# A change to a kernel

A Trainium2 kernel in raw Bass. Each change is traced through the code before it is run; then its result is given, and at the end why.

## The inputs

From the reference program:

~~~python
D_MODEL = 1024
BATCH = 1
SEQ = 256
DEPTH = 1
CHUNK = 64
MIX_W = D_MODEL
POOL_W = MIX_W // 2
CONV_W = MIX_W - POOL_W
POOL_WINDOWS = (2, 4, 8, 16)
N_POOL_GROUPS = len(POOL_WINDOWS)
POOL_GROUP_W = POOL_W // N_POOL_GROUPS
N_CONV_GROUPS = 4
CONV_K = 3
IN_PROJ_W = POOL_W + 3 * CONV_W
MEM_LEN = 256
N_XHEADS = 4
XHEAD_DIM = D_MODEL // N_XHEADS
N_EXPERTS = 32
TOP_K = 4
D_FF = D_MODEL
SWIGLU_LIMIT = 7.0
SWIGLU_ALPHA = 1.702
EXPERT_BLOCK = 256
RMS_EPS = 1e-5
kernel_name = "hybrid_pool_conv_xattn_moe_encoder"
_drawn_inputs = setup_inputs
def setup_inputs(seed: int = 0) -> dict:
    key = jax.random.key(seed)
    ks = jax.random.split(key, 24)
    f32 = jnp.float32
    nrm = lambda k, shape, scale: jax.random.normal(k, shape, f32) * scale
    gain = lambda k, shape: 1.0 + 0.05 * jax.random.normal(k, shape, f32)
    L = DEPTH
    return {
        "x": jax.random.normal(ks[0], (BATCH, SEQ, D_MODEL), f32),
        "mem": jax.random.normal(ks[1], (BATCH, MEM_LEN, D_MODEL), f32),
        "g_mix": gain(ks[2], (L, D_MODEL)),
        "w_in": nrm(ks[3], (L, D_MODEL, IN_PROJ_W), D_MODEL ** -0.5),
        "w_pool": nrm(ks[4], (L, N_POOL_GROUPS, POOL_GROUP_W, POOL_GROUP_W), POOL_GROUP_W ** -0.5),
        "pool_scale": 1.0 + 0.1 * jax.random.normal(ks[5], (L, POOL_W), f32),
        "conv_w": nrm(ks[6], (L, CONV_K, CONV_W), CONV_K ** -0.5),
        "w_out": nrm(ks[7], (L, MIX_W, D_MODEL), MIX_W ** -0.5),
        "g_xattn": gain(ks[8], (L, D_MODEL)),
        "g_mem": gain(ks[9], (L, D_MODEL)),
        "w_q": nrm(ks[10], (L, D_MODEL, D_MODEL), D_MODEL ** -0.5),
        "w_k": nrm(ks[11], (L, D_MODEL, D_MODEL), D_MODEL ** -0.5),
        "w_v": nrm(ks[12], (L, D_MODEL, D_MODEL), D_MODEL ** -0.5),
        "w_o": nrm(ks[13], (L, D_MODEL, D_MODEL), D_MODEL ** -0.5),
        "g_moe": gain(ks[14], (L, D_MODEL)),
        "w_router": nrm(ks[15], (L, D_MODEL, N_EXPERTS), D_MODEL ** -0.5),
        "b_router": nrm(ks[16], (L, N_EXPERTS), 0.01),
        "w_gate_up": nrm(ks[17], (L, N_EXPERTS, D_MODEL, 2 * D_FF), D_MODEL ** -0.5),
        "b_gate_up": nrm(ks[18], (L, N_EXPERTS, 2 * D_FF), 0.01),
        "w_down": nrm(ks[19], (L, N_EXPERTS, D_FF, D_MODEL), D_FF ** -0.5),
        "b_down": nrm(ks[20], (L, N_EXPERTS, D_MODEL), 0.01),
        "g_final": gain(ks[21], (D_MODEL,)),
    }
def setup_inputs(seed=0):
    import zlib
    import numpy as np
    out = dict(_drawn_inputs(seed))
    spreads = {}
    factors = {'g_xattn': 3.219,
     'g_mem': 4.112,
     'b_gate_up': 35.745,
     'b_down': 40.721,
     'g_moe': 2.812,
     'b_router': 7.214}
    for name, (base, spread) in spreads.items():
        noise = np.random.default_rng([zlib.crc32(name.encode()), seed]).standard_normal(out[name].shape)
        drawn = base * np.exp(spread * noise) if base else spread * noise
        out[name] = __import__('jax').numpy.asarray(drawn.astype(out[name].dtype))
    for name, factor in factors.items():
        out[name] = (out[name] * factor).astype(out[name].dtype)
    return out
~~~

## The kernel

This version passes the check below. Parts that the changes do not touch are left out, as marked.

~~~python
from contextlib import ExitStack
import numpy as np
import concourse.bass as bass
from concourse import mybir
# ... lines 5 to 10 stand in the diff
P = 128
D = 1024
KC = D // P
SEQ = 256
TC = SEQ // P
HALF = 512
GROUPS = 4
WINDOWS = (2, 4, 8, 16)
PAD = max(WINDOWS)
CONV_K = 3
# ... lines 21 to 26 stand in the diff
LIMIT = 7.0
ALPHA = 1.702
EPS = 1e-5
FAR = 1e30
RING = 16
FRONT_RING = 10
CHUNK = 2048
UNROLL = 4
PER_EXPERT = 12
BODY = UNROLL * PER_EXPERT
W_IN_ORDER = (0, 1, 4, 6, 2, 5, 7, 3)
FRONT = 8 + 5 * 4
SLOT_ORDER = (10, 8, 9, 13, 0, 1, 2, 3, 14, 15, 4, 5, 12, 6, 7, 11)
EXTRA = 2
HI_BUFS, LO_BUFS = 4, 2
ROW_MIX, ROW_XATTN, ROW_MEM, ROW_MOE, ROW_POOL, ROW_CONV = 0, 8, 16, 24, 32, 36
N_ROWS = 48
A_USES = ["u0", "u1", "C0", "v0", "B0", "C1", "pool0", "v1", "pool1", "B1", "k0", "k1", "k2", "k3",
          "q0", "q1", "s0", "q2", "s1", "q3", "s2", "s3", "o0", "o1", "o2", "o3", "logits"]
T_USES = [["mem0", "mem2", "x0", "x2", "scale", "h0", "h2", "P0", "P2", "g0", "g2"],
          ["vec", "mem1", "mem3", "x1", "x3", "h1", "h3", "P1", "P3", "g1", "g3"]]
HI_ORDER = [f"{name}{i}" for name in ("mem", "x", "h", "o") for i in range(4)]
def a_use(name):
    return A_USES.index(name)
def t_use(name):
    b = 0 if name in T_USES[0] else 1
    return b, T_USES[b].index(name) + 1
def program(nc, x, mem, g_mix, w_in, w_pool, pool_scale, conv_w, w_out, g_xattn, g_mem, w_q, w_k,
            w_v, w_o, g_moe, w_router, b_router, w_gate_up, b_gate_up, w_down, b_down, g_final, out):
    with ExitStack() as ctx:
        def sb(name, shape, dt=F32):
            return ctx.enter_context(nc.sbuf_tensor(name, shape, dt))
        def sem(name):
            return ctx.enter_context(nc.semaphore(name))
        base = (nc.sbuf_base + 63) // 64 * 64
        sb("arena", [P, (RING + 8) * CHUNK + 1552])
        def at(name, unit, shape, dt=F32, skip=0):
            return nc.alloc_sbuf_tensor_at(name, shape, dt, offset=base + 4 * (int(unit * CHUNK) + skip))
        ring = at("ring", 0, [P, RING, CHUNK])
        mn_hi, mn_lo = at("mn_hi", 12, [P, KC, SEQ], F32R), at("mn_lo", 13, [P, KC, SEQ], F32R)
        mix_hi, mix_lo = at("mix_hi", 14, [P, KC, SEQ], F32R), at("mix_lo", 15, [P, KC, SEQ], F32R)
        mem_squares = at("mem_squares", 14, [P, TC, D])
        probsT = at("probsT", 12, [P, HEADS, TC, SEQ])
        qT = at("qT", 14, [P, KC, SEQ])
        probs = at("probs", 15, [P, TC, HEADS, SEQ])
        x_squares = at("x_squares", 17, [P, TC, D])
        h_rows = at("h_rows", 16, [P, TC, D])
        n_rows = at("n_rows", 17, [P, TC, D])
        hn_hi, hn_lo = at("hn_hi", 18, [P, KC, SEQ], F32R), at("hn_lo", 19, [P, KC, SEQ], F32R)
        gT = at("gT", 18, [P, KC, SEQ])
        mem_rows, kT = at("mem_rows", 20, [P, TC, D]), at("kT", 20, [P, KC, SEQ])
        u_pad = at("u_pad", 10, [P, GROUPS, PAD + SEQ])
        win = [at(f"win{i}", 10, [P, PAD + SEQ], skip=(GROUPS + i) * (PAD + SEQ)) for i in range(2)]
        early = at("early", 10, [P, PAD], skip=(GROUPS + 2) * (PAD + SEQ))
        v_rows = at("v_rows", 21, [P, TC, D])
        w_hi = [at(f"w_hi{i}", unit, [P, CHUNK // 2], F32R) for i, unit in enumerate((22, 22.5, 11, 11.5))]
        w_lo = [at(f"w_lo{i}", 23 + 0.5 * i, [P, CHUNK // 2], F32R) for i in range(LO_BUFS)]
        c_buf = at("c_buf", 24, [P, 2, SEQ])
        z_pad = at("z_pad", 24, [P, 2, 2 + SEQ], skip=512)
        z_acc = at("z_acc", 24, [P, SEQ], skip=1032)
        mem_scale = at("mem_scale", 24, [P, SEQ], skip=1032 + SEQ)
        xg_sb = at("xg_sb", 19, [P, HALF])
        xT = [at(f"xT{i}", 19, [P, HALF], skip=HALF * (1 + i)) for i in range(2)]
# ... lines 90 to 105 stand in the diff
        vec_rows = sb("vec_rows", [N_ROWS, P])
        vec = sb("vec", [P, N_ROWS])
        wp_sb = sb("wp_sb", [P, GROUPS, P])
        wr_sb = sb("wr_sb", [P, KC, E])
        br_sb = sb("br_sb", [P, E])
        stat = sb("stat", [P, 5, 4, TC])
        eps = sb("eps", [P, 1])
        warm = sb("warm", [P, 1])
        smax = sb("smax", [P, 4, HEADS, TC])
        lg = sb("lg", [P, TC, E + 8])
        top = sb("top", [P, TC, 8])
        marked = sb("marked", [P, TC, E + 8])
        mask = sb("mask", [P, TC, E])
        ex = sb("ex", [P, TC, E])
        small = sb("small", [P, 3, TC])
        gate = sb("gate", [P, TC, E + 1])
        place = sb("place", [P, TC, E + 1])
        cnt_i = sb("cnt_i", [1, E], I32)
        most_f = sb("most_f", [1, 1])
        most_i = sb("most_i", [1, 1], I32)
        ps = ctx.enter_context(nc.psum_tensor("ps", [P, 8, HALF], F32))
        bank_row = (2, 3, 4, 5)
        bank_t = (6, 7)
        bank_xg, bank_y = 2, 3
        slot_full = [sem(f"slot_full{i}") for i in range(RING)]
# ... lines 131 to 144 stand in the diff
        squares, root, scaled = sem("squares"), sem("root"), sem("scaled")
        mixed = sem("mixed")
        pooled = sem("pooled")
        z_used = sem("z_used")
        h_added = sem("h_added")
        neg_max, exps, probs_ok = sem("neg_max"), sem("exps"), sem("probs_ok")
        route_neg, route_exp, masked = sem("route_neg"), sem("route_exp"), sem("masked")
        rstd_ok = sem("rstd_ok")
        warmed = sem("warmed")
        ranked, counted, routed = sem("ranked"), sem("counted"), sem("routed")
        link = sem("link")
        step_link = sem("step_link")
        onehot_ok, sel_ok, selg_ok = sem("onehot_ok"), sem("sel_ok"), sem("selg_ok")
        xg_full, xg_ok, xT_full, xT_ok = sem("xg_full"), sem("xg_ok"), sem("xT_full"), sem("xT_ok")
        gT_full, g_ok = sem("gT_full"), sem("g_ok")
        glu_ok, sig_ok, act_ok = sem("glu_ok"), sem("sig_ok"), sem("act_ok")
        aT_full, aT_ok, y_ok = sem("aT_full"), sem("aT_ok"), sem("y_ok")
        sc_full, sc_added = sem("sc_full"), sem("sc_added")
        end_squares, end_link, stored = sem("end_squares"), sem("end_link"), sem("stored")
        end_root, end_out = sem("end_root"), sem("end_out")
        block = ctx.enter_context(nc.Block())
        def columns(w, c):
            return w[0].rearrange("(k p) n -> p k n", p=P)[:, :, 256 * c:256 * (c + 1)]
        def rows(w, c):
            return w[0, 256 * c:256 * (c + 1), :].rearrange("(a p) n -> p a n", p=P)
# ... lines 170 to 198 left out
        def a_complete(eng, name):
# ... lines 200 to 203 left out
            return ps[:, a_use(name) % 2, :], a_free[a_use(name) % 2]
# ... lines 205 to 210 left out
        def expert_source(e, c):
            if c < 8:
                return w_gate_up[0, bass.ds(e, 1), P * c:P * (c + 1), :].rearrange("o p n -> p (o n)")
            return w_down[0, bass.ds(e, 1), 256 * (c - 8):256 * (c - 7), :].rearrange("o (a p) n -> p (o a) n", p=P)
# ... lines 215 to 219 left out
        def more_rounds(eng, most, body):
            k_reg = eng.alloc_register(f"rounds_{eng.engine.name}")
            eng.reg_mov(k_reg, 0)
            with eng.If(most > CAP):
                for b in range(1, ROUNDS):
                    with eng.Fori(0, E) as e:
                        with eng.If(eng.value_load(cnt_i[0:1, bass.ds(e, 1)], min_val=0, max_val=SEQ) > CAP * b):
                            k = eng.snap(k_reg, min_val=0, max_val=SEQ * TOP_K // CAP)
                            body(b, e, k)
                            eng.reg_add(k_reg, k_reg, 1)
            return eng.snap(k_reg, min_val=0, max_val=SEQ * TOP_K // CAP)
        @block.sync
        def _(sp):
            for c in range(TC):
                sp.dma_start(mem_rows[:, c, :], mem[0, P * c:P * (c + 1), :]).then_inc(mem_in[c], 16)
            rows_of = [(ROW_MIX, g_mix[0].rearrange("(c p) -> c p", p=P)),
                       (ROW_XATTN, g_xattn[0].rearrange("(c p) -> c p", p=P)),
                       (ROW_MEM, g_mem[0].rearrange("(c p) -> c p", p=P)),
                       (ROW_MOE, g_moe[0].rearrange("(c p) -> c p", p=P)),
                       (ROW_POOL, pool_scale[0].rearrange("(c p) -> c p", p=P)),
                       (ROW_CONV, conv_w[0].rearrange("k (c p) -> (k c) p", p=P))]
            for r, src in rows_of:
                sp.dma_start(vec_rows[r:r + src.shape[0], :], src).then_inc(vec_in, 16)
            for q, (_, src) in enumerate(front):
                if q == 2:
                    for c in range(TC):
                        sp.dma_start(h_rows[:, c, :], x[0, P * c:P * (c + 1), :]).then_inc(x_in[c], 16)
                if q >= FRONT_RING:
                    sp.wait_ge(w_lo_ok, 2 * (q - FRONT_RING + 1))
                dst = ring[:, q % FRONT_RING, :].rearrange("p (k n) -> p k n", k=src.shape[1])
                sp.dma_start(dst, src).then_inc(slot_full[q % FRONT_RING], 16)
            for n, slot in enumerate(SLOT_ORDER):
                if slot == 10:
                    sp.wait_ge(mixed, 8)
                elif slot == 13:
# ... lines 255 to 262 stand in the diff
                elif slot == 12:
                    a_complete(sp, "o3")
                elif slot == 11:
                    sp.wait_ge(halves_used, 2 * FRONT)
                else:
                    last = max(q for q in range(FRONT) if q % FRONT_RING == slot)
                    sp.wait_ge(w_lo_ok, 2 * (last + 1))
                sp.dma_start(as_target(ring[:, slot, :], n % PER_EXPERT), expert_source(n // PER_EXPERT, n % PER_EXPERT)) \
                    .then_inc(slot_full[slot], 16)
            for i in range(EXTRA):
                if i == 0:
                    sp.wait_ge(halves_used, 2 * FRONT)
                else:
                    a_complete(sp, "logits")
                n = RING + i
                sp.dma_start(as_target(extra[i][:], n % PER_EXPERT), expert_source(n // PER_EXPERT, n % PER_EXPERT)) \
                    .then_inc(extra_full[i], 16)
            def stream(n, turn=0):
                slot = SLOT_ORDER[(n - EXTRA) % RING]
                before = n - RING if n >= 2 * RING + EXTRA else n - RING - EXTRA
                sp.wait_ge(chunks_used, turn * BODY + (before + 1))
                sp.dma_start(as_target(ring[:, slot, :], n % PER_EXPERT),
                             expert_source(turn * UNROLL + n // PER_EXPERT, n % PER_EXPERT)).then_inc(slot_full[slot], 16)
            most = load_most(sp)
            for n in range(RING + EXTRA, 2 * RING + EXTRA):
                stream(n)
            streamed = 2 * RING + EXTRA
            turns = (total - streamed) // BODY
            with sp.Fori(0, turns) as turn:
                for i in range(BODY):
                    stream(streamed + i, turn)
            sp.dma_start(gfin[:], g_final.partition_broadcast(P)).then_inc(gfin_in, 16)
            for n in range(streamed + turns * BODY, total):
                stream(n)
            def load_again(b, e, k):
                sp.wait_ge(chunks_used, k * PER_EXPERT + total)
                for c in range(PER_EXPERT):
                    slot = SLOT_ORDER[c]
                    sp.dma_start(as_target(ring[:, slot, :], c), expert_source(e, c)).then_inc(slot_full[slot], 16)
            more_rounds(sp, most, load_again)
            for c in range(TC):
                for half in range(2):
                    part = slice(half * HALF, (half + 1) * HALF)
                    sp.wait_ge(end_out, 2 * c + half + 1)
                    sp.dma_start(out[0, P * c:P * (c + 1), part], n_rows[:, c, part]).then_inc(stored, 16)
            sp.wait_ge(stored, 16 * TC * 2)
        @block.gpsimd
        def _(pool):
            pool.memset(ident[:], 0.0).then_inc(cleared, 1)
            pool.memset(tri[:], 1.0).then_inc(cleared, 1)
            pool.wait_ge(cleared, 2)
            pool.affine_select(out=ident[:], in_=ident[:], compare_op=ALU.not_equal, fill=1.0, base=0,
# ... lines 315 to 320 stand in the diff
            pool.memset(z_pad[:, :, 0:2], 0.0).then_inc(consts, 1)
            pool.iota(count_r[:], pattern=[[1, PAD]], base=1, channel_multiplier=0,
                      allow_small_or_imprecise_dtypes=True).then_inc(consts, 1)
            pool.iota(slot_no[:], pattern=[[1, CAP]], base=1, channel_multiplier=0,
                      allow_small_or_imprecise_dtypes=True).then_inc(consts, 1)
            pool.memset(gate[:, :, E:E + 1], 0.0).then_inc(consts, 1)
            pool.memset(place[:, :, E:E + 1], 0.0).then_inc(consts, 1)
            pool.memset(lg[:, :, E:E + 8], -FAR).then_inc(consts, 1)
# ... lines 329 to 334 stand in the diff
                    pool.wait_ge(halves_used, j - LO_BUFS + 1)
                src = half_of(j // 2, j % 2)
                shape = dict(k=src.shape[1])
# ... lines 338 to 344 stand in the diff
                b, n = t_use(name)
                if n > 1:
                    pe.wait_ge(t_free[b], n - 1)
                return ps[:, bank_t[b], :], t_full[b]
            def transpose_rows(name, src, pair):
                bank, done = t_begin(f"{name}{pair}")
                for c in range(2):
                    for t in range(TC):
                        k = 2 * pair + c
                        mm = pe.transpose(bank[:, c * SEQ + t * P:c * SEQ + (t + 1) * P],
                                          src[:, t, k * P:(k + 1) * P], ident[:])
                mm.then_inc(done, 1)
            def keep_clock(n):
                for _ in range(n):
                    pe.matmul(ps[:, bank_row[3], 0:P], ident[:], ident[:], start=True, stop=True)
            def a_begin(name):
                n = a_use(name)
                if n >= 2:
                    pe.wait_ge(a_free[n % 2], n // 2)
                return ps[:, n % 2, :]
            def split_half(j):
                return w_hi[j % HI_BUFS], w_lo[j % LO_BUFS]
            def column_half(bank, j, src_hi, src_lo):
                hi, lo = (w[:].rearrange("p (k n) -> p k n", k=KC) for w in split_half(j))
                pe.wait_ge(w_hi_ok, j + 1)
                for n, (w, src) in enumerate(((hi, src_hi), (hi, src_lo), (lo, src_hi))):
                    if n == 2:
                        pe.wait_ge(w_lo_ok, j + 1)
                    for k in range(KC):
                        mm = pe.matmul(bank[:, (j % 2) * SEQ:(j % 2 + 1) * SEQ], w[:, k, :], src[:, k, :],
                                       start=(n == 0 and k == 0), stop=(n == 2 and k == KC - 1),
                                       skip_group_check=True)
# ... lines 377 to 381 left out
            def project_rows(use, k, src_hi, src_lo, bank_free=None):
# ... lines 383 to 389 left out
                for n, r in order:
# ... lines 391 to 394 left out
                    t, half = r % 2, r // 2
                    w, src = passes[n]
                    mm = pe.matmul(ps[:, bank_row[r], :], src[:, k, t * P:(t + 1) * P],
                                   w[:, half * HALF:(half + 1) * HALF], start=(n == 0 and k == 0),
                                   stop=(n == 2 and k == KC - 1), skip_group_check=True)
# ... lines 400 to 402 left out
            pe.wait_ge(consts, 1)
            keep_clock(9)
            pe.wait_ge(vec_in, 16 * 6)
            bank, done = t_begin("vec")
            pe.transpose(bank[:, 0:N_ROWS], vec_rows[:], ident[0:N_ROWS, 0:N_ROWS]).then_inc(done, 1)
# ... lines 408 to 411 left out
            for k in range(KC):
                b, n = t_use(f"mem{k // 2}")
# ... lines 414 to 419 left out
            def pool_product(i):
                bank = a_begin(f"pool{i}")
                pe.wait_ge(pooled, 2 * (i + 1))
                if i == 0:
                    pe.wait_ge(wp_in, 16)
                for g in range(2):
                    mm = pe.matmul(bank[:, g * SEQ:(g + 1) * SEQ], wp_sb[:, 2 * i + g, :], u_pad[:, 2 * i + g, PAD:],
                                   start=True, stop=True, skip_group_check=True)
                mm.then_inc(a_full, 1)
            pe.wait_ge(t_free[0], t_use("x2")[1])
            pe.wait_ge(t_free[1], t_use("x3")[1])
            for name in A_USES[:A_USES.index("k0")]:
# ... lines 432 to 435 left out
                if name == "u1":
                    bank, done = t_begin("scale")
                    pe.wait_ge(diag_ok, 1)
                    pe.wait_ge(consts, N_CONSTS)
# ... lines 440 to 448 left out
            bank = a_begin("k3")
            column_half(bank, 2 * chunk_of["k3"], mn_hi, mn_lo)
            transpose_rows("h", n_rows, 2), transpose_rows("h", n_rows, 3)
            column_half(bank, 2 * chunk_of["k3"] + 1, mn_hi, mn_lo)
            pe.wait_ge(t_free[0], t_use("h2")[1])
            pe.wait_ge(t_free[1], t_use("h3")[1])
            def query(h):
                project_columns(f"q{h}", hn_hi, hn_lo)
            def scores(h):
                bank = a_begin(f"s{h}")
                pe.wait_ge(a_free[a_use(f"q{h}") % 2], a_use(f"q{h}") // 2 + 1)
                if h == 0:
                    pe.wait_ge(a_free[a_use("k3") % 2], a_use("k3") // 2 + 1)
                    pe.wait_ge(a_free[a_use("k2") % 2], a_use("k2") // 2 + 1)
                for t in range(TC):
                    for a in range(2):
                        mm = pe.matmul(bank[:, t * SEQ:(t + 1) * SEQ], qT[:, 2 * h + a, t * P:(t + 1) * P],
                                       kT[:, 2 * h + a, :], start=(a == 0), stop=(a == 1), skip_group_check=True)
                mm.then_inc(a_full, 1)
            def turn_probs(h):
                bank, done = t_begin(f"P{h}")
                pe.wait_ge(probs_ok, h + 1)
                for m in range(TC):
                    for t in range(TC):
                        mm = pe.transpose(bank[:, m * SEQ + t * P:m * SEQ + (t + 1) * P],
                                          probs[:, t, h, m * P:(m + 1) * P], ident[:])
                mm.then_inc(done, 1)
            def attend(h):
                bank = a_begin(f"o{h}")
                b, n = t_use(f"P{h}")
# ... lines 479 to 481 left out
                for f in range(2):
                    for m in range(TC):
                        mm = pe.matmul(bank[:, f * SEQ:(f + 1) * SEQ],
                                       v_rows[:, m, (2 * h + f) * P:(2 * h + f + 1) * P], probsT[:, h, m, :],
                                       start=(m == 0), stop=(m == TC - 1), skip_group_check=True)
                mm.then_inc(a_full, 1)
            def project_head(h):
                n = a_use(f"o{h}")
                pe.wait_ge(a_free[n % 2], n // 2 + 1)
# ... lines 491 to 500 left out
            pe.wait_ge(wr_in, 16)
            def logits(pair):
                b, n = t_use(f"g{pair}")
                pe.wait_ge(t_free[b], n)
                for k in (2 * pair, 2 * pair + 1):
                    for t in range(TC):
                        mm = pe.matmul(ps[:, t, 0:E], gT[:, k, t * P:(t + 1) * P], wr_sb[:, k, :],
                                       start=(k == 0), stop=(k == KC - 1), skip_group_check=True)
# ... lines 509 to 516 left out
            pe.wait_ge(masked, TC)
            pe.wait_ge(consts, N_CONSTS)
            bank = ps[:, 0, :]
            pe.matmul(bank[:, 0:E], tri[:], mask[:, 0, :], start=True, stop=True, skip_group_check=True)
            pe.matmul(bank[:, E:2 * E], ones[:], mask[:, 0, :], start=True, stop=False, skip_group_check=True)
            pe.matmul(bank[:, E:2 * E], tri[:], mask[:, 1, :], start=False, stop=True,
                      skip_group_check=True).then_inc(ranked, 1)
            pe.matmul(ps[:, 1, 0:E], ones[:], mask[:, 0, :], start=True, stop=False, skip_group_check=True)
            pe.matmul(ps[:, 1, 0:E], ones[:], mask[:, 1, :], start=False, stop=True,
                      skip_group_check=True).then_inc(counted, 1)
            def gather(s):
                pe.wait_ge(sel_ok, s + 1)
                for t in range(TC):
                    for half in range(2):
                        mm = pe.matmul(ps[CAP * half:CAP * (half + 1), bank_xg, :], sel[:, t, :],
                                       n_rows[:, t, half * HALF:(half + 1) * HALF], start=(t == 0), stop=(t == TC - 1),
                                       skip_group_check=True)
                mm.then_inc(xg_full, 1)
            def turn_tokens(s):
                pe.wait_ge(xg_ok, s + 1)
                for j in range(4):
                    mm = pe.transpose(ps[:, bank_t[0], j * P:(j + 1) * P], xg_sb[:, j * P:(j + 1) * P], ident[:])
                mm.then_inc(xT_full, 1)
            def gate_up(s, par, wait_chunk, ahead=1):
                pe.wait_ge(onehot_ok, s + ahead)
# ... lines 542 to 548 stand in the diff
                    w = wait_chunk(k)
                    lhsT = xT[par][:, (k % 4) * P + CAP * (k // 4):(k % 4) * P + CAP * (k // 4 + 1)]
                    for bank in range(2):
                        for half in range(2):
                            mm = pe.matmul(ps[CAP * half:CAP * (half + 1), bank, :], lhsT,
                                           w[:, bank * D + half * HALF:bank * D + (half + 1) * HALF], start=False,
                                           stop=(k == KC - 1), skip_group_check=True)
                    mm.then_inc(chunks_used, 1)
            def turn_gates(s, par, ahead=1):
                pe.wait_ge(selg_ok, s + ahead)
                for t in range(TC):
                    mm = pe.transpose(ps[:, bank_t[1], t * P:(t + 1) * P],
                                      selg[par][:, t, :, :].rearrange("p d s -> p (d s)"), ident[:])
                mm.then_inc(gT_full, 1)
            def turn_act(s):
                pe.wait_ge(act_ok, s + 1)
                pe.wait_ge(g_ok, s + 1)
                for j in range(4):
                    mm = pe.transpose(ps[:, bank_t[1], j * P:(j + 1) * P], act[:, j * P:(j + 1) * P], ident[:])
                mm.then_inc(aT_full, 1)
# ... lines 569 to 575 stand in the diff
                    w = wait_chunk(c)
                    for a in range(2):
                        k = 2 * (c - 8) + a
                        lhsT = actT[:, (k % 4) * P + CAP * (k // 4):(k % 4) * P + CAP * (k // 4 + 1)]
                        for half in range(2):
                            mm = pe.matmul(ps[CAP * half:CAP * (half + 1), bank_y, :], lhsT,
                                           w[:, a * D + half * HALF:a * D + (half + 1) * HALF], start=False,
                                           stop=(k == KC - 1), skip_group_check=True)
                    mm.then_inc(chunks_used, 1)
            def scatter(s):
                pe.wait_ge(y_ok, s + 1)
                for t in range(TC):
                    for half in range(2):
                        rws = slice(CAP * half, CAP * (half + 1))
                        mm = pe.matmul(ps[:, (4 if t == 0 else 2) + half, :], g_sb[rws, t * P:(t + 1) * P],
                                       y_sb[rws, :], start=True, stop=True, skip_group_check=True)
                    mm.then_inc(sc_full, 1)
            keep_clock(3)
            pe.wait_ge(scaled, 2 + TC)
# ... lines 595 to 602 stand in the diff
                for u in range(UNROLL):
                    def ring_chunk(c, u=u):
                        return expert_chunk(pe, u * PER_EXPERT + c, turn)
                    s = e0 + u
                    gate_up(s, u % 2, ring_chunk)
                    gather(s + 1)
                    turn_gates(s, u % 2)
                    bias_down(u % 2)
                    turn_act(s)
                    turn_tokens(s + 1)
                    down(s, ring_chunk)
                    scatter(s)
            experts()
            with pe.Fori(1, E // UNROLL) as turn:
                experts(turn)
            def again(b, e, k):
                s = k + E
                def ring_chunk(c):
                    slot = SLOT_ORDER[c]
                    pe.wait_ge(slot_full[slot], k * 16 + 16 * (front_uses[slot] + len(range(c, total - EXTRA, RING)) + 1))
                    return ring[:, slot, :]
                gather(s + 1)
                turn_tokens(s + 1)
                gate_up(s, 0, ring_chunk, ahead=2)
                turn_gates(s, 0, ahead=2)
# ... lines 628 to 633 left out
        def _(act_e):
# ... lines 635 to 641 left out
            def square(n, c, src, junk, done):
                act_e.activation(junk[:, c, :], src[:, c, :], ACT.Square, scale=D ** -0.5,
                                 accum_out=stat[:, n - 1, 0, c:c + 1]).then_inc(done, 1)
            def root_of(n):
                act_e.wait_ge(squares, TC * n)
                act_e.activation(stat[:, n - 1, 1, :], stat[:, n - 1, 0, :], ACT.Sqrt, bias=eps[:]).then_inc(root, 1)
            def t_out(name, fn):
                b, n = t_use(name)
                act_e.wait_ge(t_full[b], n)
# ... lines 651 to 672 left out
            act_e.wait_ge(consts, N_CONSTS)
# ... lines 674 to 695 left out
            for r in range(4):
                row_complete(act_e, "w_v", r)
                act_e.activation(v_rows[:, r % 2, (r // 2) * HALF:(r // 2 + 1) * HALF], ps[:, bank_row[r], :], ACT.Copy,
# ... lines 699 to 718 left out
            def softmax(h):
                n = a_use(f"s{h}")
                act_e.wait_ge(neg_max, h + 1)
                for t in range(TC):
                    ins = act_e.activation(probs[:, t, h, :], ps[:, n % 2, t * SEQ:(t + 1) * SEQ], ACT.Exp,
                                           bias=smax[:, 1, h, t:t + 1], scale=HEAD_DIM ** -0.5,
# ... lines 725 to 727 left out
                act_e.sem_inc(a_free[n % 2], 1)
# ... lines 729 to 751 left out
            for t in range(TC):
                act_e.activation(ex[:, t, :], lg[:, t, 0:E], ACT.Exp, bias=small[:, 0, t:t + 1]).then_inc(route_exp, 1)
# ... lines 754 to 786 left out
            for c in range(TC):
# ... lines 788 to 790 left out
                act_e.activation(stat[:, 4, 1, c:c + 1], stat[:, 4, 0, c:c + 1], ACT.Sqrt, bias=eps[:]).then_inc(end_root, 1)
        @block.vector
        def _(dve):
# ... lines 794 to 813 left out
            def t_with_gain(name, dst, row, pair):
                b, n = t_use(f"{name}{pair}")
                dve.wait_ge(t_full[b], n)
                gain = vec[:, row + 2 * pair:row + 2 * pair + 2].unsqueeze(2).broadcast_to([P, 2, SEQ])
# ... lines 818 to 820 left out
            def lo_tiles(name, pair, dst_hi, dst, row):
                b, _ = t_use(f"{name}{pair}")
                dve.wait_ge(hi_ok, HI_ORDER.index(f"{name}{pair}") + 1)
                for c in range(2):
                    k = 2 * pair + c
                    ins = dve.scalar_tensor_tensor(out=dst[:, k, :], in0=ps[:, bank_t[b], c * SEQ:(c + 1) * SEQ],
                                                   scalar=vec[:, row + k:row + k + 1],
                                                   in1=dst_hi[:, k, :].bitcast(F32), op0=ALU.mult, op1=ALU.subtract)
# ... lines 829 to 837 left out
            dve.wait_ge(consts, N_CONSTS)
            linked(dve.tensor_scalar(z_acc[:, 0:P], ident[:], stat[:, 1, 2, 0:1], None, ALU.mult))
            dve.tensor_scalar(z_acc[:, P:2 * P], ident[:], stat[:, 1, 2, 1:2], None, ALU.mult).then_inc(diag_ok, 1)
# ... lines 841 to 843 left out
            for g, w in enumerate(WINDOWS):
                if g == 2:
                    b, n = t_use("scale")
                    dve.wait_ge(t_full[b], n)
                    dve.tensor_copy(mem_scale[:], ps[:, bank_t[b], 0:SEQ]).then_inc(t_free[b], 1)
                    dve.wait_ge(t_free[b], n)
                if g % 2 == 0:
                    n = a_use(f"u{g // 2}")
                    dve.wait_ge(a_free[n % 2], n // 2 + 1)
# ... lines 853 to 859 left out
                linked(dve.tensor_tensor(frame[:, PAD:PAD + w], early[:, 0:w], frame[:, PAD:PAD + w], ALU.subtract))
                dve.scalar_tensor_tensor(out=frame[:, PAD + w:], in0=src[:, PAD + w:], scalar=1.0 / w,
                                         in1=frame[:, PAD + w:], op0=ALU.mult, op1=ALU.subtract).then_inc(pooled, 1)
                dve.wait_ge(pooled, g + 1)
            def conv_in(i):
                n = a_use(f"C{i}")
                dve.wait_ge(a_free[n % 2], n // 2 + 1)
# ... lines 867 to 869 left out
                dve.wait_ge(done, a_use(f"v{i}") // 2 + 1)
# ... lines 871 to 876 left out
            def conv_out(i):
                bank, done = a_complete(dve, f"B{i}")
                for a in range(2):
# ... lines 880 to 888 left out
                    mix_done(dve.tensor_tensor(mix_lo[:, 4 + 2 * i + a, :], z_acc[:],
                                               mix_hi[:, 4 + 2 * i + a, :].bitcast(F32), ALU.subtract))
                dve.sem_inc(done, 1)
            def pool_out(i):
                bank, done = a_complete(dve, f"pool{i}")
                for a in range(2):
# ... lines 895 to 897 left out
                    mix_done(dve.scalar_tensor_tensor(out=mix_lo[:, g, :], in0=bank[:, a * SEQ:(a + 1) * SEQ],
                                                      scalar=scale, in1=mix_hi[:, g, :].bitcast(F32), op0=ALU.mult,
                                                      op1=ALU.subtract))
                dve.sem_inc(done, 1)
            def keys_out(c):
                bank, done = a_complete(dve, f"k{c}")
                dve.tensor_tensor(kT[:, 2 * c:2 * c + 2, :], bank.rearrange("p (a m) -> p a m", a=2),
                                  mem_scale[:].unsqueeze(1).broadcast_to([P, 2, SEQ]), ALU.mult).then_inc(done, 1)
# ... lines 906 to 908 left out
            def add_rows(use):
                for r in range(4):
                    row_complete(dve, use, r)
                    part = h_rows[:, r % 2, (r // 2) * HALF:(r // 2 + 1) * HALF]
                    dve.tensor_tensor(part, ps[:, bank_row[r], :], part, ALU.add).then_inc(h_added, 1)
# ... lines 914 to 931 left out
            def turned(h):
                b, n = t_use(f"P{h}")
                dve.wait_ge(t_full[b], n)
                dve.tensor_copy(probsT[:, h, :, :], ps[:, bank_t[b], :].rearrange("p (c t) -> p c t", c=TC)).then_inc(t_free[b], 1)
            def out_head(h):
                bank, done = a_complete(dve, f"o{h}")
                dve.wait_ge(hi_ok, HI_ORDER.index(f"o{h}") + 1)
                dve.tensor_tensor(hn_lo[:, 2 * h:2 * h + 2, :], bank.rearrange("p (a b) -> p a b", a=2),
                                  hn_hi[:, 2 * h:2 * h + 2, :].bitcast(F32), ALU.subtract).then_inc(done, 1)
# ... lines 941 to 954 left out
            dve.wait_ge(consts, N_CONSTS)
            dve.wait_ge(br_in, 16)
# ... lines 957 to 964 left out
            dve.wait_ge(masked, TC)
            def gates():
                dve.wait_ge(route_exp, TC)
                linked_pair(lambda t: dve.scalar_tensor_tensor(out=gate[:, t, 0:E], in0=ex[:, t, :], scalar=1.0,
                                                               in1=mask[:, t, :], op0=ALU.mult, op1=ALU.mult,
                                                               accum_out=small[:, 1, t:t + 1]))
                linked(dve.reciprocal(small[:, 2, :], small[:, 1, :]))
                linked_pair(lambda t: dve.tensor_scalar(gate[:, t, 0:E], gate[:, t, 0:E], small[:, 2, t:t + 1], None,
                                                        ALU.mult))
            def places():
                dve.wait_ge(ranked, 1)
                ranks = ps[:, 0, 0:TC * E].rearrange("p (c e) -> p c e", c=TC)
                linked(dve.scalar_tensor_tensor(out=place[:, :, 0:E], in0=ranks, scalar=1.0, in1=mask[:],
                                                op0=ALU.add, op1=ALU.mult))
            def counts():
                dve.wait_ge(counted, 1)
                number = ps[0:1, 1, 0:E]
                linked(dve.tensor_copy(cnt_i[:], number))
                linked(dve.tensor_reduce(most_f[:], number, AX.X, ALU.max))
                dve.tensor_copy(most_i[:], most_f[:]).then_inc(routed, 1)
            def select(s, e, par, shift=0):
                at = place[:, :, bass.ds(e, 1)].broadcast_to([P, TC, CAP])
                slots = slot_no[:].unsqueeze(1).broadcast_to([P, TC, CAP])
                if shift:
                    dve.scalar_tensor_tensor(out=sel[:], in0=at, scalar=float(shift), in1=slots, op0=ALU.subtract,
# ... lines 990 to 996 stand in the diff
                    ins = dve.tensor_tensor(selg[par][:, :, d, :], sel[:],
                                            gate[:, :, bass.ds(e, 1)].broadcast_to([P, TC, CAP]), ALU.mult)
                ins.then_inc(selg_ok, 1)
                dve.wait_ge(selg_ok, s + 1)
            def tokens_out(s, par):
                dve.wait_ge(xT_full, s + 1)
                gain = vec[:, ROW_MOE:ROW_MOE + KC].rearrange("p (h j) -> p j h", h=2).unsqueeze(3).broadcast_to([P, 4, 2, CAP])
                dve.tensor_tensor(xT[par][:].rearrange("p (j h s) -> p j h s", j=4, h=2),
                                  ps[:, bank_t[0], :].rearrange("p (j h s) -> p j h s", j=4, h=2), gain,
                                  ALU.mult).then_inc(xT_ok, 1)
            def activate(s):
                dve.wait_ge(chunks_used, s * PER_EXPERT + KC)
                dve.tensor_scalar(glu[:], ps[:, 0, :], LIMIT, None, ALU.min).then_inc(glu_ok, 1)
                dve.tensor_scalar(lin[:], ps[:, 1, :], LIMIT, -LIMIT, ALU.min, ALU.max).then_inc(step_link, 1)
                dve.wait_ge(glu_ok, s + 1)
                dve.wait_ge(step_link, s * 2 + 1)
                dve.scalar_tensor_tensor(out=lin[:], in0=lin[:], scalar=1.0, in1=glu[:], op0=ALU.add, op1=ALU.mult).then_inc(step_link, 1)
                dve.wait_ge(step_link, s * 2 + 2)
                dve.wait_ge(sig_ok, s + 1)
                dve.tensor_tensor(act[:], lin[:], sig[:], ALU.mult).then_inc(act_ok, 1)
            def add_back(s):
                for t in range(TC):
                    b = 4 if t == 0 else 2
                    dve.wait_ge(sc_full, s * TC + t + 1)
# ... lines 1021 to 1039 left out
            def again(b, e, k):
                s = k + E
                select(s + 1, e, 0, shift=CAP * b)
# ... lines 1043 to 1052 left out
            dve.wait_ge(gfin_in, 16)
            dve.wait_ge(sc_added, k * TC + E * TC)
            for c in range(TC):
# ... lines 1056 to 1058 left out
                for half in range(2):
                    part = slice(half * HALF, (half + 1) * HALF)
                    dve.scalar_tensor_tensor(out=n_rows[:, c, part], in0=h_rows[:, c, part],
                                             scalar=stat[:, 4, 2, c:c + 1], in1=gfin[:, part], op0=ALU.mult,
                                             op1=ALU.mult).then_inc(end_out, 1)
_INS = ["x", "mem", "g_mix", "w_in", "w_pool", "pool_scale", "conv_w", "w_out", "g_xattn", "g_mem", "w_q", "w_k", "w_v",
        "w_o", "g_moe", "w_router", "b_router", "w_gate_up", "b_gate_up", "w_down", "b_down", "g_final"]
def kernel(**inputs):
# ... lines 1067 to 1074 left out
    out = nc.dram_tensor("out_h", (1, SEQ, D), F32, kind="ExternalOutput").ap()
# ... lines 1076 to 1078 left out
~~~

## The check

Each version is built for the chip and then run in the instruction-level simulator with its race detector on. The run must end, and the outputs must be finite and agree with the reference within bounds. A version can fail by a data race, a semaphore race, a deadlock, NaN or inf, wrong values, a read of memory that it has not written, or a refusal by the build. The simulator fills memory that was never written with NaN and refuses most reads of bytes that still belong to an earlier tile.

## Change 1, to the kernel above

~~~diff
--- before.py
+++ after.py
@@ -5,6 +5,7 @@
 F32 = mybir.dt.float32
 F32R = mybir.dt.float32r
 I32 = mybir.dt.int32
+BF16 = mybir.dt.bfloat16
 ALU = mybir.AluOpType
 ACT = mybir.ActivationFunctionType
 AX = mybir.AxisListType
@@ -21,6 +22,7 @@
 HEADS = 4
 HEAD_DIM = D // HEADS
 E = 32
+PARTS = 3
 TOP_K = 4
 CAP = 64
 ROUNDS = SEQ // CAP
@@ -90,16 +92,18 @@
         g_sb = at("g_sb", 19, [P, SEQ], skip=3 * HALF)
         glu, lin, sig, act = (at(n, 22, [P, HALF], skip=HALF * i) for i, n in enumerate(("glu", "lin", "sig", "act")))
         h_squares = at("h_squares", 22, [P, TC, D])
-        bgu_sb = at("bgu_sb", 20, [E, 2 * D])
+        bias = at("bias", 20, [PARTS * E, 3 * D], BF16)
+        bias_raw = at("bias_raw", 17, [P, 3 * D // 4])
+        bias_part = [at(f"bias_part{i}", 24, [P, 3 * D // 4], BF16, skip=3 * D // 8 * i) for i in range(PARTS)]
         actT, y_sb = at("actT", 21, [P, HALF]), at("y_sb", 21, [P, HALF], skip=HALF)
         extra = [at("extra0", 23, [P, CHUNK]), at("extra1", 18, [P, CHUNK])]
         gfin = at("gfin", 18, [P, D])
-        bdn_sb = at("bdn_sb", 24, [E, D])
         sel = at("sel", 21.5, [P, TC, CAP])
         selg = [at(f"selg{i}", 21.5, [P, TC, 2, CAP], skip=128 + 256 * i) for i in range(2)]
-        onehot = [at(f"onehot{i}", 21.5, [E, CAP], skip=640 + CAP * i) for i in range(2)]
+        onehot = [at(f"onehot{i}", 21.5, [PARTS * E, CAP], BF16, skip=640 + CAP * i) for i in range(2)]
         ident = sb("ident", [P, P])
         tri = sb("tri", [P, P])
+        expert_id = sb("expert_id", [PARTS * E, E + 2], BF16)
         ones = sb("ones", [P, P])
         slot_no = sb("slot_no", [P, CAP])
         count_r = sb("count_r", [P, PAD])
@@ -131,14 +135,15 @@
         extra_full = [sem(f"extra_full{i}") for i in range(EXTRA)]
         x_in = [sem("x_in0"), sem("x_in1")]
         mem_in = [sem("mem_in0"), sem("mem_in1")]
-        vec_in, wp_in, wr_in, br_in, bgu_in, bdn_in, gfin_in = (
-            sem(n) for n in ("vec_in", "wp_in", "wr_in", "br_in", "bgu_in", "bdn_in", "gfin_in"))
+        vec_in, wp_in, wr_in, br_in, raw_in, bias_in, gfin_in = (
+            sem(n) for n in ("vec_in", "wp_in", "wr_in", "br_in", "raw_in", "bias_in", "gfin_in"))
         w_hi_ok, w_lo_ok = sem("w_hi_ok"), sem("w_lo_ok")
         halves_used = sem("halves_used")
         chunks_used = sem("chunks_used")
         mem_rstd_ok, diag_ok = sem("mem_rstd_ok"), sem("diag_ok")
         hi_ok = sem("hi_ok")
         cleared, consts = sem("cleared"), sem("consts")
+        bias_split = sem("bias_split")
         a_full, a_free = sem("a_full"), [sem("a_free0"), sem("a_free1")]
         t_full, t_free = [sem("t_full0"), sem("t_full1")], [sem("t_free0"), sem("t_free1")]
         row_full, row_free = sem("row_full"), sem("row_free")
@@ -255,8 +260,13 @@
                     a_complete(sp, "k3")
                 elif slot == 14:
                     a_complete(sp, "s3")
-                    sp.dma_start(bgu_sb[:], b_gate_up[0]).then_inc(bgu_in, 16)
-                    sp.dma_start(bdn_sb[:], b_down[0]).then_inc(bdn_in, 16)
+                    sp.wait_ge(bias_split, 2 * PARTS - 1)
+                    for i in range(PARTS):
+                        part = bias[E * i:E * (i + 1), :]
+                        sp.dma_start(part[:, 0:2 * D].rearrange("e (q n) -> e q n", q=4), bias_part[i][:, 0:HALF]) \
+                            .then_inc(bias_in, 16)
+                        sp.dma_start(part[:, 2 * D:].rearrange("e (q n) -> e q n", q=4), bias_part[i][:, HALF:]) \
+                            .then_inc(bias_in, 16)
                 elif slot == 15:
                     b, uses = t_use("P3")
                     sp.wait_ge(t_full[b], uses)
@@ -315,6 +325,10 @@
                                pattern=[[-1, P]], channel_multiplier=1).then_inc(consts, 1)
             pool.affine_select(out=tri[:], in_=tri[:], compare_op=ALU.is_gt, fill=0.0, base=0,
                                pattern=[[1, P]], channel_multiplier=-1).then_inc(consts, 1)
+            pool.memset(expert_id[:, E:E + 2], 0.0).then_inc(consts, 1)
+            pool.wait_ge(consts, 3)
+            for i in range(PARTS):
+                pool.tensor_copy(expert_id[E * i:E * (i + 1), 0:E], ident[E * i:E * (i + 1), E * i:E * (i + 1)]).then_inc(consts, 1)
             pool.memset(ones[:], 1.0).then_inc(consts, 1)
             pool.memset(eps[:], EPS).then_inc(consts, 1)
             pool.memset(u_pad[:, :, 0:PAD], 0.0).then_inc(consts, 1)
@@ -329,6 +343,21 @@
             pool.dma_start(wp_sb[:], w_pool[0].rearrange("g c d -> c g d")).then_inc(wp_in, 16)
             pool.dma_start(br_sb[:], b_router[0].partition_broadcast(P)).then_inc(br_in, 16)
             pool.dma_start(wr_sb[:], w_router[0].rearrange("(k p) e -> p k e", p=P)).then_inc(wr_in, 16)
+            def load_biases():
+                b, n = t_use("h3")
+                pool.wait_ge(t_full[b], n)
+                pool.dma_start(bias_raw[:, 0:HALF], b_gate_up[0].rearrange("e (q n) -> (e q) n", q=4)).then_inc(raw_in, 16)
+                pool.dma_start(bias_raw[:, HALF:], b_down[0].rearrange("e (q n) -> (e q) n", q=4)).then_inc(raw_in, 16)
+            def split_biases():
+                pool.wait_ge(raw_in, 32)
+                n = a_use("k3")
+                pool.wait_ge(a_free[n % 2], n // 2 + 1)
+                for i in range(PARTS):
+                    if i:
+                        pool.tensor_tensor(bias_raw[:], bias_raw[:], bias_part[i - 1][:], ALU.subtract).then_inc(bias_split, 1)
+                        pool.wait_ge(bias_split, 2 * i)
+                    pool.tensor_copy(bias_part[i][:], bias_raw[:]).then_inc(bias_split, 1)
+                    pool.wait_ge(bias_split, 2 * i + 1)
             for j in range(2 * FRONT):
                 pool.wait_ge(w_hi_ok, j + 1)
                 if j >= LO_BUFS:
@@ -338,7 +367,11 @@
                 pool.tensor_tensor(w_lo[j % LO_BUFS][:].rearrange("p (k n) -> p k n", **shape), src,
                                    w_hi[j % HI_BUFS][:].rearrange("p (k n) -> p k n", **shape).bitcast(F32),
                                    ALU.subtract).then_inc(w_lo_ok, 1)
-        N_CONSTS = 11
+                if j == 45:
+                    load_biases()
+                if j == 47:
+                    split_biases()
+        N_CONSTS = 12 + PARTS
         @block.tensor
         def _(pe):
             def t_begin(name):
@@ -542,7 +575,7 @@
                 for bank in range(2):
                     for half in range(2):
                         pe.matmul(ps[CAP * half:CAP * (half + 1), bank, :], onehot[par][:],
-                                  bgu_sb[:, bank * D + half * HALF:bank * D + (half + 1) * HALF], start=True, stop=False,
+                                  bias[:, bank * D + half * HALF:bank * D + (half + 1) * HALF], start=True, stop=False,
                                   skip_group_check=True)
                 pe.wait_ge(xT_ok, s + ahead)
                 for k in range(KC):
@@ -569,7 +602,8 @@
             def bias_down(par):
                 for half in range(2):
                     pe.matmul(ps[CAP * half:CAP * (half + 1), bank_y, :], onehot[par][:],
-                              bdn_sb[:, half * HALF:(half + 1) * HALF], start=True, stop=False, skip_group_check=True)
+                              bias[:, 2 * D + half * HALF:2 * D + (half + 1) * HALF], start=True, stop=False,
+                              skip_group_check=True)
             def down(s, wait_chunk):
                 pe.wait_ge(aT_ok, s + 1)
                 for c in range(8, PER_EXPERT):
@@ -595,8 +629,7 @@
             gather(0)
             keep_clock(4)
             turn_tokens(0)
-            pe.wait_ge(bgu_in, 16)
-            pe.wait_ge(bdn_in, 16)
+            pe.wait_ge(bias_in, 16 * 2 * PARTS)
             most = load_most(pe)
             def experts(turn=None):
                 e0 = 0 if turn is None else turn * UNROLL
@@ -990,7 +1023,7 @@
                                              op1=ALU.is_equal).then_inc(sel_ok, 1)
                 else:
                     dve.tensor_tensor(sel[:], slots, at, ALU.is_equal).then_inc(sel_ok, 1)
-                dve.tensor_copy(onehot[par][:], ident[0:E, bass.ds(e, 1)].broadcast_to([E, CAP])).then_inc(onehot_ok, 1)
+                dve.tensor_copy(onehot[par][:], expert_id[:, bass.ds(e, 1)].broadcast_to([PARTS * E, CAP])).then_inc(onehot_ok, 1)
             def weigh(s, e, par):
                 dve.wait_ge(sel_ok, s + 1)
                 for d in range(2):
~~~

### Trace

1. Hunks in order.
- `BF16` and `PARTS = 3` are added.
- `bgu_sb` and `bdn_sb` go. New are `bias` (unit 20, [96, 3072] bf16), `bias_raw` (unit 17, [128, 768] fp32) and `bias_part0..2` (unit 24, [128, 768] bf16, skip 0, 384, 768). `onehot` becomes [96, 64] bf16. `expert_id` is [96, 34] bf16.
- Semaphores `raw_in`, `bias_in` replace `bgu_in`, `bdn_in`; `bias_split` is new.
- Sync, slot 14: waits `bias_split >= 5`, then six SBUF-to-SBUF DMAs `bias_part[i]` to `bias`.
- Pool: a memset of `expert_id[:, 32:34]`, `wait_ge(consts, 3)`, three copies from `ident`.
- Pool: `load_biases` and `split_biases`, called at j = 45 and j = 47; `N_CONSTS = 15`.
- PE: `gate_up` and `bias_down` read `bias`; the wait becomes `bias_in >= 96`.
- DVE: `select` builds `onehot` from `expert_id`.

2. Space. `bias` holds 6144 bytes per partition, inside unit 20's 8192. `bias_raw` holds 3072 bytes at unit 17. `bias_part` ends at word 768 + 384 = 1152 of unit 24, and the arena gives 1552 there. `onehot` shrinks. `expert_id` adds 68 bytes per partition.

3. `consts` count. Old increments: ident, tri, ones, eps, u_pad, z_pad, count_r, slot_no, gate, place, lg = 11, matching the old constant. New: 11 + 1 + 3 = 15 = 12 + PARTS. At `pool.wait_ge(consts, 3)` only three increments have been issued (two `affine_select`, one memset), so the value 3 means all three finished, and the copies read a finished `ident`. `pe.wait_ge(consts, 1)` still has the ident select as first increment in the Pool queue. The copies use partitions 0-31, 32-63, 64-95, the same range for input and output. Readers on DVE come after `dve.wait_ge(consts, N_CONSTS)`. Column 32, reached by a look-ahead `select` with e = E (as `place` has E + 1 columns), is covered by the memset. Closed.

4. `load_biases` overwrites words 0-767 of unit 17, which is `n_rows[:, 0, 0:768]` and `x_squares`. The last front reader of `n_rows` is `transpose_rows("h", n_rows, 3)`. `t_use("h3")` gives b = 1, n = 7, and `t_full[1] >= 7` is raised by the last transpose of h3. The Trainium skill, TensorE: Matmul & The Clock Gate, states that matmuls end in program order, so h0 to h2 are finished too. The writers of `n_rows` precede those reads.

5. Who writes `n_rows` next? The MoE norm, read by `gather` behind `scaled >= 2 + TC`; its lines are left out. It follows the w_o projection, whose halves are j = 48..55 if w_o is the last of the 28 front chunks. `column_half` shows the pattern `pe.wait_ge(w_lo_ok, j + 1)`. Pool raises `w_lo_ok` to 49 only after `split_biases` ends in `wait_ge(bias_split, 5)`. So the last access to `bias_raw` precedes w_lo 48, the w_o products, `h_added`, and the norm. The chain holds from the printed order.

6. `split_biases`, by hand. `raw_in >= 32` is the full count of both DMAs. i = 0: copy to part0, `bias_split` 1, wait 1. i = 1: subtract, 2, wait 2; copy, 3, wait 3. i = 2: subtract, 4, wait 4; copy, 5, wait 5. Each Pool read of a Pool write has its own completion wait, and Sync's `2 * PARTS - 1` = 5 is reached. All operands are SBUF, start partition 0. Three bf16 parts carry about 24 bits of mantissa, so the sum is near fp32.

7. `bias_part` overwrites `c_buf` (words 0-511), `z_pad` (512-1027) and `z_acc[0:120]` (1032-1151); `mem_scale` starts at 1288 and is untouched. The guard: `a_use("k3")` = 13, so `a_free[1] >= 7`. Odd uses are u1, v0, C1, v1, B1, k1, k3: seven, and the seventh is raised by `keys_out(3)` on DVE. The last `z_acc` read is in `conv_out(1)`, wrapped in `mix_done`, and released by `dve.sem_inc(done, 1)` for B1, the fifth. PE's `a_begin("k1")` waits for 5 and `a_begin("k3")` for 6, so the seventh increment is unique and follows conv_out. The body of `mix_done` is left out. `c_buf` readers in `conv_in` are released with v0 and v1 earlier on the same count. Pool's own `z_pad` memset is covered by DVE's `consts` wait on that chain.

8. Deadlock at j = 45 and 47? Pool has issued w_lo 0..45 when it waits for h3. PE reaches h3 between the two halves of k3, needing `w_lo_ok >= 2 * chunk_of["k3"] + 1`. The `front` list is left out. The PE order puts queries after k3, so four q chunks and four o chunks follow k3, which bounds its chunk at 19 and its halves at 39. Both waits, h3 and k3, are then met by work that needs only j ≤ 39. Loads for chunk q wait `w_lo_ok >= 2 * (q - 9)`, at most 36. Sync's new wait at slot 14 comes after all front loads; the earlier slots 10, 8, 9, 13, 0-3 wait on `mixed`, k3 and `w_lo_ok` up to 48 (slot 3, last q = 23). Pool waits for nothing that Sync issues after slot 14. No cycle.

9. The six DMAs. Destination `bias` aliases `kT`; `a_complete(sp, "s3")` stands before them, and the score matmuls are the last `kT` readers. Source [128, 512] with partition 4e + q; destination [32, 4, 512] with expert e on partition 32i + e and q stepping 512 elements inside the row. `"e (q n) -> (e q) n"` gives the same order, 65536 elements each side. The down part: source [128, 256], destination [32, 4, 256] at column 2048 + 256q; matches. Dtypes are bf16 on both sides, so Sync needs no cast. The Trainium skill, DMA: Bandwidth & Descriptors, warns against a later dim stepping whole partitions on the SBUF side; here only dim 0 steps partitions, and runs are contiguous. PE waits for 96, the total of six, so no partial count passes. Every byte of `bias` [96, 3072] is written before its first read. Unit 24 has no later writer printed, now that `bdn_sb` is gone.

10. Matmuls. `onehot` [96, 64] bf16 against `bias` [96, 512] bf16, both from partition 0, output 64 partitions by 512 fp32, one bank. Row 32i + e of `expert_id` column e is 1, so the product sums the three parts. `start=True` is unchanged and the two halves write different quadrants, so the accumulation bits behave as before; fp32 matmuls then add onto fp32 PSUM. `onehot[0]` takes words 640-671 and `onehot[1]` 704-735, clear of `selg` (ends at 640). The dynamic column e addresses a 2-byte element of an SBUF read, aligned to its size; the row is 68 bytes. The removed waits `bgu_in`, `bdn_in` are both replaced by `bias_in`.

11. Weighing. No count disagrees, no cycle appears and the indices match. The riskiest new access is the Pool write to `bias_part` over `z_acc`, `z_pad` and `c_buf`, closed by `pool.wait_ge(a_free[n % 2], n // 2 + 1)`; next is `bias_raw` inside `n_rows`, closed by the h3 wait and the `w_lo_ok` chain. Remaining doubt lies in lines left out and in the build's handling of the reshaping DMA. The forecast is a pass.

Verdict before the run: it passes the check (chance of passing: 73 in 100).

### Result

The version failed with a data race.

~~~text
RaceCondition: Serialization hazard (Pool instruction with Q7 core 0 writing SBUF partitions 32-47 then Pool instruction with Q7 core 2 writing SBUF partitions 32-47): the earlier instruction is Pool instruction #12 and engine Pool is only synchronized with Pool instructions through #10 when the current instruction issues; two Q7 cores both reading, or both writing, the same 16 SBUF partitions at the same time can corrupt data and hang the Pool engine (seen on trn2 hardware). Make the Pool engine wait for the earlier instruction's completion before it issues the current one.
Earlier instruction:
I-989 :  PL TensorCopy out=[dt.bfloat16@expert_id_set+1088:[[34, 32], [1, 32]]] in=[dt.float32@ident_set+4128:[[128, 32], [1, 32]]]  update:S[consts]++1
Current instruction:
I-991 :  PL Memset out=[dt.float32@ones_set:[[128, 128], [1, 128]]] mode=Const constant=1065353216  update:S[consts]++1
~~~

## Trying a fix

The message names two Pool writes. I-989 is the `tensor_copy` with i = 1: offset 1088 is 32 rows of 34 elements, so it starts at partition 32. I-991 is the memset of `ones`, from partition 0. Q7 cores count from the operand's start partition, so core 0 serves partitions 32-47 in the copy and core 2 serves them in the memset. The change's `pool.wait_ge(consts, 3)` precedes all three copies; nothing waits after them. Step 3 compared ranges within a copy, not the cores of the next instruction. The i = 2 copy has the same slip: core 0 against core 4 on partitions 64-79. A repair must await all copies before `ones`: 3 + PARTS = 6 increments. One wait there covers both; the copies themselves use disjoint partitions.

~~~diff
--- before.py
+++ after.py
@@ -330,4 +330,5 @@
             for i in range(PARTS):
                 pool.tensor_copy(expert_id[E * i:E * (i + 1), 0:E], ident[E * i:E * (i + 1), E * i:E * (i + 1)]).then_inc(consts, 1)
+            pool.wait_ge(consts, 3 + PARTS)
             pool.memset(ones[:], 1.0).then_inc(consts, 1)
             pool.memset(eps[:], EPS).then_inc(consts, 1)
~~~

At the new wait exactly six `consts` increments have been issued, so 6 means that every copy has finished, and later increments are issued after the wait. `N_CONSTS` stays 15, no space is added, and the wait needs only Pool's own work, so it brings no cycle. The remaining printed Pool compute operands start at partition 0. The risk is a second fault, hidden until now, in the bias split, the reshaping DMAs or the left-out lines; a pass is likely. Chance of passing: 82 in 100.

The patched version passed the check.

The run confirms that one wait before `pool.memset(ones[:], 1.0)` removes the race; the patched version was not run on a chip. The patch cures the fault: all three copies finish before the memset is issued. Not every copy had to be awaited, as the try said: the copy with i = 0 starts at partition 0, as the memset does, so only those with i = 1 and i = 2 clash with it; the wait takes in all three because they raise the same semaphore. It gives up the overlap of the copies with that memset and no part of the change. The printed code shows no other place to mend.

## Why change 1 failed

Two Q7 cores must not both write, or both read, the same 16 partitions at once, even in different tensors; this comes from the message. The Trainium skill, GPSIMD Engine Reference, adds that consecutive Pool instructions are no barrier between cores. Before the change every printed Pool compute operand started at partition 0, so each group kept one core. On trn2 such overlaps have been seen to corrupt data and hang the engine.

The trace in hindsight. Step 3 went wrong: "The copies use partitions 0-31, 32-63, 64-95, the same range for input and output. Readers on DVE come after `dve.wait_ge(consts, N_CONSTS)`. ... Closed." It checked the producer before the copies and the DVE readers after them, but not the next Pool instruction. The diff showed both signs: copies that start at partitions 32 and 64, unlike every other printed Pool compute instruction, and a memset over all 128 partitions directly after them with no wait between. Step 11 therefore ranked `bias_part` and `bias_raw` as riskiest; both stand unchanged in the patched version.

To carry over. When a change adds or moves a Pool compute instruction, compare the start partitions of its operands with those of the other Pool compute instructions that can still be running beside it, not only its direct neighbours. Where both read, or both write, the same 16 partitions, in any tensor, and the different start partitions give them to different Q7 cores, Pool must wait for the earlier one's completion before it issues the later one.
